# A change to a kernel

A Trainium2 kernel in raw Bass. Each change is traced through the code before it is run; then its result is given, and at the end why.

## The inputs

From the reference program:

~~~python
D_MODEL = 1024
BATCH = 1
SEQ = 512
DEPTH = 2
GRID_W = 64
CTX_LEN = 256
N_MIXERS = 2
GLA_HEADS = 4
GLA_DK = D_MODEL // 2
GLA_DV = D_MODEL
GLA_DK_HEAD = GLA_DK // GLA_HEADS
GLA_DV_HEAD = GLA_DV // GLA_HEADS
GLA_LOW_RANK = 16
GLA_GATE_NORM = 16.0
GLA_CHUNK = 64
ROPE_BASE = 10000.0
NA_HEADS = 16
NA_HEAD_DIM = D_MODEL // NA_HEADS
NA_KH = 8
NA_KW = 16
D_FF = 2816
CONV_W = 3
EPS = 1e-6
BLOCK = 128
MLA_HEADS = 8
MLA_NOPE = 64
MLA_ROPE = 32
MLA_V = 64
MLA_Q_RANK = 384
MLA_KV_RANK = 256
SB_HEADS = 8
SB_DIM = 64
RET_HEADS = 8
RET_DK = 64
RET_DV = 64
BRANCH_WIDTH = 512
N_BRANCH = 3
D_FF_2 = 4 * D_MODEL
IN_SIZES = (MLA_Q_RANK, MLA_KV_RANK, MLA_ROPE,
            SB_HEADS * SB_DIM, SB_HEADS * SB_DIM, SB_HEADS * SB_DIM,
            RET_HEADS * RET_DK, RET_HEADS * RET_DK, RET_HEADS * RET_DV, RET_HEADS * RET_DV,
            N_BRANCH * D_MODEL)
D_IN = sum(IN_SIZES)
_drawn_inputs = setup_inputs
def setup_inputs(seed=0):
    out = dict(first_inputs(seed))
    for name, value in second_inputs(seed + 1).items():
        if name != "x":
            out[name + "_2"] = value
    return out
def setup_inputs(seed=0):
    import zlib
    import numpy as np
    out = dict(_drawn_inputs(seed))
    spreads = {}
    factors = {'norm1_g': 4.853,
     'norm2_g': 4.669,
     'ffn_conv_b': 7.171,
     'gla_a_b': 4.37,
     'gla_norm_g': 8.0,
     'na_rpb': 8.0,
     'norm_mix_g_2': 2.799,
     'mla_q_norm_g_2': 8.0,
     'mla_kv_norm_g_2': 8.0,
     'ret_norm_g_2': 6.805,
     'final_norm_g_2': 8.12,
     'norm_mlp_g_2': 5.118}
    for name, (base, spread) in spreads.items():
        noise = np.random.default_rng([zlib.crc32(name.encode()), seed]).standard_normal(out[name].shape)
        drawn = base * np.exp(spread * noise) if base else spread * noise
        out[name] = __import__('jax').numpy.asarray(drawn.astype(out[name].dtype))
    for name, factor in factors.items():
        out[name] = (out[name] * factor).astype(out[name].dtype)
    return out
~~~

## The kernel

This version passes the check below. Parts that the changes do not touch are left out, as marked.

~~~python
import itertools
import numpy as np
import concourse.bass as bass
from concourse import mybir
ALU = mybir.AluOpType
ACT = mybir.ActivationFunctionType
AX = mybir.AxisListType
F32 = mybir.dt.float32
F32R = mybir.dt.float32r
U8 = mybir.dt.uint8
I32 = mybir.dt.int32
D = 1024
T0, TC, TL = 768, 256, 512
FF = 2816
KB = 1024
# ... lines 16 to 22 left out
ONE = [(0, TL)]
TOK6 = [128 * i for i in range(6)]
TOK4 = [128 * i for i in range(4)]
class Line:
    def __init__(self, e, sem, at, real):
        self.e, self.sem, self.at, self.real, self.n, self.met, self.came = e, sem, at, real, 0, {}, {}
    def did(self, *name):
        self.n += 1
        self.at[name] = (self.sem, self.n)
        return self.sem
    def note(self, *name):
        self.at[name] = (self.sem, self.n)
    def lands(self, sem, *name):
        self.came[sem.name] = self.came.get(sem.name, 0) + 16
        self.at[name] = (sem, self.came[sem.name])
        return sem
    def wait_ge(self, *names):
        if not self.real:
            return
        most = {}
        for name in names:
            sem, value = self.at[name]
            if value > most.get(sem.name, (None, self.met.get(sem.name, 0)))[1]:
                most[sem.name] = (sem, value)
        for sem, value in most.values():
            self.e.wait_ge(sem, value)
            self.met[sem.name] = value
# ... lines 50 to 61 left out
def weight_plan():
    plan, side_at = [], []
    def S(name, idx, k0, kt, cols, banks):
        plan.append((name, idx, k0, kt, tuple(cols), sum(w for _, _, w in cols), tuple(banks)))
# ... lines 66 to 70 left out
    V = (0, 1, 2, 3, 4, 5)
# ... lines 72 to 77 left out
        for _ in range(n):
# ... lines 79 to 81 left out
        side = ada(fill)
        for half in range(2):
# ... lines 84 to 101 left out
    side = ada(FILL_IN)
    for ct in range(8):
# ... lines 104 to 113 left out
    for ct in range(8):
# ... lines 115 to 119 left out
    for ct in range(8):
# ... lines 121 to 123 left out
    for ct in range(8):
        S("na_w_qkv", (0,), 0, 8, plain(128 * ct), next(turn))
    turn = turns(8, 2)
    for ct in range(8, 16):
# ... lines 128 to 131 left out
    for ct in range(8):
# ... lines 133 to 136 left out
        for ct in range(5):
# ... lines 138 to 162 left out
        for ct in range(8):
# ... lines 164 to 169 left out
        for ct in range(8):
            S("w_out_2", (l,), 0, 8, plain(128 * ct), next(turn))
        turn = turns(8, 1)
        for half in range(2):
# ... lines 174 to 185 left out
        at = 0
# ... lines 187 to 226 left out
    for k, half, v in itertools.product(range(2), repeat=3):
# ... lines 228 to 257 left out
def build(nc, A, out):
    sm = small_layout()
    plan, side_at = weight_plan()
# ... lines 261 to 272 left out
    def at(name, shape, dt, off):
        return nc.alloc_sbuf_tensor_at(name, shape, dt, offset=BASE + int(off))
    def ring(name, n, off, shape=(128, TL), dt=F32):
        size = 4 * int(np.prod(shape[1:]))
        full = tuple(slice(None) for _ in shape)
        return [at(f"{name}{i}", list(shape), dt, off + size * i)[full] for i in range(n)]
    P0 = 46 * KB
    oC, oA, oX0, oV, oR, oT = (P0 + x * KB for x in (0, 24, 72, 96, 120, 144))
    SMT = at("small", [128, 448], F32, 0)
# ... lines 282 to 286 left out
    FIX = at("fix", [128, 256], F32, 4 * KB)
    IDENT, ONES = FIX[:, 0:128], FIX[:, 128:256]
    CS = at("cs", [128, 48], F32, 5 * KB)
# ... lines 290 to 293 left out
    PS = [nc.alloc_psum_tensor(f"ps{i}", [128, 512], F32)[:, :] for i in range(8)]
    X = at("x", [128, 8, T0], F32, oC)
    XT, CTX = A["x_t"].rearrange("(k p) t -> p k t", p=128), A["ctx_t"].rearrange("(k p) t -> p k t", p=128)
    def col(name, i=0):
        a, _ = sm[name]
        return SMT[:, a + i:a + i + 1]
# ... lines 300 to 326 left out
    NORM = [(ring(f"nrs{b}_", 1, oV + 8 * KB * b), ring(f"ntr{b}_", 3, oV + 2 * KB + 8 * KB * b)) for b in range(2)]
# ... lines 328 to 395 left out
    def lat(t, k):
        return t[:, k, TC:]
    BH = at("bh", [128, 8, TL], F32R, oA)
    BL = at("bl", [128, 8, TL], F32R, oA + 16 * KB)
    B = Buf(BH, BL)
    TAB = at("tab", [128, 4, TL], F32, oA + 32 * KB)
    C2 = at("c2", [128, 1024], F32, oA + 40 * KB)
# ... lines 403 to 412 stand in the diff
    CQ = at("cq", [128, 5, TL], F32, oX0 + 36 * KB)
    CH = at("ch", [128, 5, TL], F32R, oX0 + 16 * KB)
    CL = at("cl", [128, 5, TL], F32R, oX0 + 26 * KB)
    C = Buf(CH, CL)
    VM = at("vm", [128, 4, 512], F32, W)
    KR = at("kr", [128, TL], F32, W + 8 * KB)[:, :]
# ... lines 419 to 425 left out
    def sv(kt, h=None):
        if h is None:
            return X[:, 2 * kt:2 * kt + 2, 0:256]
        return X[:, 2 * kt + h // 4, 64 * (h % 4):64 * (h % 4) + 64]
# ... lines 430 to 448 left out
    UTMP = ring("utmp", 2, oX0 + 66 * KB)
    UH = at("uh", [128, 16, TL], F32R, oX0)
    UL = at("ul", [128, 16, TL], F32R, oX0 + 32 * KB)
    U = Buf(UH, UL)
    RL = ring("rl", 3, oX0 + 80 * KB)
# ... lines 454 to 459 stand in the diff
    def sb_block(rings, h, x):
# ... lines 461 to 471 left out
    def input_scaled(e, q, k):
        for r, v in enumerate("lc"):
            x, rs = X[:, k, 0:TC] if r else X[:, k, TC:], NORM[r][0][0][:, 0:(TL, TC)[r]]
            q.wait_ge(("rs", "g" + v), ("x_ctx",) if r else ("x_lat", k // 4), ("sq", "x", k, r))
            e.tensor_tensor(x, x, rs, ALU.mult).then_inc(q.did("xr", k, r))
    def fence(name):
        return [(name, n) for n in ("pe", "act", "dve", "pool")]
    def pe_program(q):
# ... lines 480 to 482 left out
        def chunk(name):
            i = next(count)
            assert plan[i][0] == name, (plan[i], name)
            return i
        def bank(b, *by):
            q.wait_ge(*emptied.get(b, ()))
            emptied[b] = by
            return PS[b]
        def lin(name, V, ready, segs, parts=((8, 0),)):
            ps, job = None, None
            for pi, (kt, x0) in enumerate(parts):
                i = chunk(name)
                if ps is None:
                    job = i + len(parts) - 1
                    ps = [PS[b] for b in plan[i][6]]
                q.wait_ge(("hi", i))
                for k in range(kt):
                    q.wait_ge(*ready(x0 + k))
                    for ti, (w, xs) in enumerate(((WHI, V.hi), (WHI, V.lo), (WLO, V.hi))):
                        if ti == 2:
                            q.wait_ge(("lo", i))
                        for si, (p, (c0, n)) in enumerate(zip(ps, segs)):
                            if pi == 0 and k == 0 and ti == 0:
                                bank(plan[i][6][si], ("ev", job, si))
                            m = e.matmul(p[:, 0:n], tiles(w, i)[:, k, :], xs[:, x0 + k, c0:c0 + n],
                                         start=pi == 0 and k == 0 and ti == 0, stop=i == job and k == kt - 1 and ti == 2,
                                         skip_group_check=True)
                m.then_inc(q.did("mm", i))
# ... lines 511 to 525 left out
        def lin_pair(names, V, ready, segs):
            js = [chunk(name) for name in names]
            ps = [[PS[b] for b in plan[i][6]] for i in js]
            for k in range(8):
                for i, p2 in zip(js, ps):
                    if k == 0:
                        for si, b in enumerate(plan[i][6]):
                            bank(b, ("ev", i, si))
                    q.wait_ge(("hi", i), *ready(k))
                    for ti, (w, xs) in enumerate(((WHI, V.hi), (WHI, V.lo), (WLO, V.hi))):
                        if ti == 2:
                            q.wait_ge(("lo", i))
                        for p, (c0, n) in zip(p2, segs):
                            m = e.matmul(p[:, 0:n], tiles(w, i)[:, k, :], xs[:, k, c0:c0 + n],
                                         start=k == 0 and ti == 0, stop=k == 7 and ti == 2, skip_group_check=True)
                    if k == 7:
                        m.then_inc(q.did("mm", i))
        def lin_tok(name, V, ready, chunks, tts, x0=0, beside=None):
            for g in range(chunks):
                i = chunk(name)
                if g == 0:
                    last = i + chunks - 1
                q.wait_ge(("hi", i), ("lo", i))
                for ti, (b, c0) in enumerate(zip(plan[i][6], tts)):
                    p = bank(b, ("ev", last, ti)) if g == 0 else PS[b]
                    for k in range(2):
                        q.wait_ge(*ready(x0 + 2 * g + k))
                        for pi, (w, xs) in enumerate(((WHI, V.hi), (WHI, V.lo), (WLO, V.hi))):
                            m = e.matmul(p, xs[:, x0 + 2 * g + k, c0:c0 + 128], tiles(w, i)[:, k, :],
                                         start=g == 0 and k == 0 and pi == 0,
                                         stop=g == chunks - 1 and k == 1 and pi == 2, skip_group_check=True)
                m.then_inc(q.did("mm", i))
                if beside:
                    beside()
        def square_sum(S, k, n, p, start, stop, r=0, buf=1):
            q.wait_ge(("sq", S, k, r), ("fix",))
            e.matmul(p[:, 0:n], ONES, SQ[buf][:, 0:n], start=start, stop=stop, skip_group_check=True
                     ).then_inc(q.did("sqmm", S, k, r))
        def stats_add(S, k, last, ctx=None):
            if last:
                p = bank(*stats_bank[S])
                q.wait_ge(("sqacc", S, last - 1) if last > 1 else ("sq", S, 0, 0), ("fix",))
                e.matmul(p, ONES, SQ[0], start=True, stop=False, skip_group_check=True).then_inc(q.did("sqmm", S, "acc"))
                square_sum(S, k, TL, p, False, True)
            if ctx is not None:
                if k == 0:
                    bank(7, ("ln", S, 1))
                square_sum(S, k, TC, PS[7], k == 0, k == 7, r=1)
        stats_bank = {}
        def with_stats(S, step, ctx=None, last=True):
            stats_bank[S] = (6, ("ln", S, 0))
            for ct in range(8):
                step(ct)
                if ct:
                    stats_add(S, ct - 1, None, ctx)
            if last:
                stats_add(S, 7, 7, ctx)
# ... lines 583 to 613 left out
        def beside(side, n=1):
# ... lines 615 to 659 left out
        side = ada_beside(FILL_IN)
# ... lines 661 to 663 left out
        for ct in range(2, 8):
# ... lines 665 to 673 left out
        for ct in range(8):
# ... lines 675 to 801 left out
        for _ in outputs(3):
# ... lines 803 to 818 left out
        def conv_ffn(i, segs, side, fill):
# ... lines 820 to 827 left out
            for half in range(2):
# ... lines 829 to 840 left out
                def out_ct(ct):
                    lin("ffn_w_out", YF, y_of, segs, ((8, 0), (3, 8)))
                    if half:
                        next(side, None)
                    else:
# ... lines 846 to 852 stand in the diff
                    q.note("fhalf", i)
# ... lines 854 to 856 left out
        lr = lambda k: [("nl", "nl", k)]
        lin_pair(["na_w_qkv", "na_w_qkv"], H, lr, [SEGL])
        for ct in range(2, 8):
            lin("na_w_qkv", H, lr, [SEGL])
        hr = h_ready("n")
        for ct in range(8, 16):
# ... lines 863 to 902 left out
        with_stats("na", lambda ct: lin("na_w_out", NY, lambda k: [("aol", "na", k)], ONE))
        def tables():
            q.note("end_tabs", "pe")
            for _ in range(4):
# ... lines 907 to 936 stand in the diff
                lin("mla_w_uq_2", C, cr, ONE, ((3, 0),))
                yield
                rotate(4 if g == 0 else 7, ("mq", l, g), PM, QR[g], ("mraw", l, g))
            def m_queries():
                lin("mla_w_uq_2", C, cr, ONE, ((3, 0),))
# ... lines 942 to 962 left out
            def m_values(n):
                j, i = MLA_ITEMS[n]
                o = bank(6, ("aol", f"mla{l}", j)) if i == 0 else PS[6]
                for c in range(i + 1):
                    q.wait_ge(("aT", l, n, 0), ("aT", l, n, 1), ("vm", l, c))
                    for b in range(2):
                        h = 2 * j + b
                        m = e.matmul(o[64 * b:64 * b + 64, 128 * i:128 * i + 128], VM[:, c, 64 * h:64 * h + 64],
                                     m_tile(MPT, n, b)[:, 128 * c:128 * c + 128], start=c == 0, stop=c == i,
                                     skip_group_check=True)
# ... lines 973 to 1116 left out
            last = last_tiles()
# ... lines 1118 to 1131 left out
            for half in range(2):
                for jj in range(16):
                    if half == 0 and jj < 2:
                        if jj:
                            lin_pair(["w_up_2", "w_up_2"], B, ur, ONE)
# ... lines 1137 to 1142 stand in the diff
                    with_stats(f"mlp{l}", down)
                else:
                    for ct in range(8):
                        down(ct)
                    q.note("uhalf", l)
        q.note("end_mlp2", "pe")
    def act_program(q):
# ... lines 1150 to 1153 left out
        last = [-1]
        def high_half():
            j = last[0] = next(made)
            q.wait_ge(("raw", j), *([("mm", j - NS)] if j >= NS else []), *([("gom", 3, 1, 1)] if 0 < j - CORE < 3 else []))
            e.activation(flat(WHI, j), raw(j), ACT.Copy).then_inc(q.did("hi", j))
        def chunk(name, held=0, until=N):
            i = next(count)
            assert plan[i][0] == name, (plan[i], name)
            while last[0] < min(i - held + LOOK, until - 1, N - 1):
                high_half()
            return i
        def ln_exp():
            if table[0] != "lnexp":
                e.preload_act_table_set("natural_log_exp_and_others")
                table[0] = "lnexp"
        def other_table(f):
            table[0] = f
        def norm_high(N_, stats, si, srcs, hi_of, mem, free, wid=D, bias=None, rbank=6):
            (rs,), tr = mem
            n = hi_of(0).shape[-1] if len(hi_of(0).shape) == 2 else TL
            ln_exp()
            q.wait_ge(("sqmm", stats, srcs - 1, si), ("small",), *free)
            e.activation(rs[:, 0:n], PS[rbank][:, 0:n], ACT.Ln, scale=1.0 / wid, bias=col("eps")
                         ).then_inc(q.did("ln", stats, si))
            q.wait_ge(("ln", stats, si))
            e.activation(rs[:, 0:n], rs[:, 0:n], ACT.Exp, scale=-0.5).then_inc(q.did("rs", N_))
            for k in range(srcs):
                t = tr[k % 3][:, 0:n]
                if len(hi_of(k).shape) == 3:
                    t = t.rearrange("p (r c) -> p r c", r=8)
                q.wait_ge(("nt", N_, k), *free)
                if bias is None:
                    e.activation(hi_of(k), t, ACT.Copy).then_inc(q.did("nh", N_, k))
                else:
                    e.activation(hi_of(k), t, ACT.Identity, bias=bias(k)).then_inc(q.did("nh", N_, k))
                if k:
                    yield
            yield
# ... lines 1192 to 1197 left out
        def square(S, k, r, src, buf, *ready):
            q.wait_ge(*ready)
            n = src.shape[-1]
            e.activation(SQ[buf][:, 0:n], src, ACT.Square).then_inc(q.did("sq", S, k, r))
        sq_by = [[], []]
# ... lines 1203 to 1210 left out
        def with_stats(S, step, ctx=False, high=None):
            def srcs(ct):
                own = [(lat(X, ct), [("x", S, ct, 0)])]
                return own + [(X[:, ct, 0:TC], [("x", S, ct, 1)])] if ctx else own
            for ct in range(8):
                step(ct)
                if ct:
                    stats_square(S, ct - 1, 7, srcs(ct - 1))
# ... lines 1219 to 1224 stand in the diff
        q.wait_ge(("cs_zero",))
        e.activation(CS[:, 0:16].rearrange("p (k v) -> p v k", v=2), SMT[:, ca:ca + 16].rearrange("p (v k) -> p v k", v=2),
                     ACT.Silu).then_inc(q.did("cs"))
        def input_squares(r, ks):
            for k in ks:
                q.wait_ge(*([("x_ctx",)] if r else [("x_lat", k // 4)]))
                e.activation(SQX[r][k], X[:, k, 0:TC] if r else lat(X, k), ACT.Square).then_inc(q.did("sq", "x", k, r))
        def input_rms(r):
            rs = NORM[r][0][0][:, 0:(TL, TC)[r]]
# ... lines 1234 to 1257 left out
        def evac_qk(i, ct):
            for si, (c0, n) in enumerate(HALF):
                q.wait_ge(("mm", i), *f0)
                e.activation((Qt if ct < 4 else Kt)[:, ct % 4, c0:c0 + n], PS[plan[i][6][si]][:, 0:n], ACT.Copy,
                             scale=128.0 ** -0.5 if ct < 4 else 1.0).then_inc(q.did("ev", i, si))
            q.note("qk", ct)
        pair = [chunk("gla_w_in", n) for n in range(2)]
        for ct, i in enumerate(pair):
            evac_qk(i, ct)
        for ct in range(2, 8):
# ... lines 1268 to 1299 left out
        for ct in range(8):
# ... lines 1301 to 1355 left out
        for _ in new:
# ... lines 1357 to 1391 left out
        for _ in outputs(3):
# ... lines 1393 to 1400 left out
        def conv_ffn(i, segs, mixer, side, fill):
# ... lines 1402 to 1405 left out
            else:
                for _ in norm_high("f1l", mixer, 0, 8, lambda k: lat(AH, k), FNORM[0], f + [("acol", 1, 1)],
                                   bias=lambda k: mod(1, 3, 0, k)):
# ... lines 1409 to 1425 left out
            for half in range(2):
# ... lines 1427 to 1436 left out
                def out_ct(ct):
# ... lines 1438 to 1446 stand in the diff
        conv_ffn(0, SEGS, "gla", iter(()), iter(()))
# ... lines 1448 to 1451 left out
        def n_norm(r, dst):
            for _ in norm_high("n" + "lc"[r], "ffn0", r, 8, dst, NNORM[r], f + [("acol", 1, 0)],
                               bias=lambda k: mod(1, 0, r, k), rbank=6 + r):
# ... lines 1455 to 1461 left out
        pair = [chunk("na_w_qkv", n) for n in range(2)]
        third = chunk("na_w_qkv")
        for ct, i in enumerate(pair + [third]):
# ... lines 1465 to 1468 left out
        for ct in range(3, 8):
            evac_q(chunk("na_w_qkv"), ct)
        for ct in range(8):
# ... lines 1472 to 1508 left out
        def tables():
            q.note("end_tabs", "act")
            for n in range(2):
# ... lines 1512 to 1517 left out
                e.activation(RR, RR, ACT.Abs).then_inc(q.did("rabs", n))
                q.wait_ge(("rabs", n))
                e.activation(TAB[:, 2 * n, :], RR, ACT.Sin, bias=col("hpi"), scale=-1.0).then_inc(q.did("cos", n))
                yield
        conv_ffn(1, [SEGL], "na", tables(), iter(()))
        def in_place(N_, stats, f):
            ln_exp()
            q.wait_ge(("sqmm", stats, 7, 0), *f)
            e.activation(PRS, PS[6], ACT.Ln, scale=1.0 / D, bias=col("eps")).then_inc(q.did("ln", stats, 0))
# ... lines 1527 to 1553 stand in the diff
                    stats_square(f"kv{l}", ct - 4, 1, [(CQ[:, ct - 1, :], [("cq", l, ct - 1)])])
                if ct == 4:
                    for _ in norm_high(f"q{l}", f"q{l}", 0, 3, lambda k: CH[:, k, :], BNORM, f, 384, rbank=6):
                        pass
            for _ in norm_high(f"kv{l}", f"kv{l}", 0, 2, lambda k: CH[:, 3 + k, :], BNORM, [("nl", f"q{l}", 2)], 256, rbank=7):
# ... lines 1559 to 1570 stand in the diff
                e.activation(QR[g], PS[7], ACT.Copy, scale=96.0 ** -0.5).then_inc(q.did("ev", i, 0))
                q.note("mraw", l, g)
            def m_queries(j):
                i = chunk("mla_w_uq_2")
                q.wait_ge(("mm", i), *(f2 if j < 2 else [("as", l, 4 * j - 5)]))
                e.activation(QN[j % 2], PS[7], ACT.Copy, scale=96.0 ** -0.5).then_inc(q.did("ev", i, 0))
# ... lines 1577 to 1607 left out
            for ti, b in enumerate(plan[i][6]):
                q.wait_ge(("mm", i), *f2)
                e.activation(VM[:, ti, :], PS[b], ACT.Copy).then_inc(q.did("ev", i, ti))
# ... lines 1611 to 1613 left out
            for n in range(16 + 4):
                if n >= 4:
                    m_values(n - 4)
                if n < 16:
                    m_weights(n)
                if 0 <= n - 2 < 16:
                    m_turn(n - 2)
                if n == 16:
                    sb_queries(0)
                if n == 17:
                    sb_keys(0)
                j, i = divmod(n, 4)
# ... lines 1626 to 1726 left out
            last_ = last_tiles()
# ... lines 1728 to 1748 left out
            def out_ct(ct):
# ... lines 1750 to 1762 left out
            pair = [chunk("w_up_2", n) for n in range(2)]
# ... lines 1764 to 1767 left out
            q.wait_ge(("sqmm", f"out{l}", 7, 0), ("small",), *f)
            e.activation(URS, PS[6], ACT.Ln, scale=1.0 / D, bias=col("eps")).then_inc(q.did("ln", f"out{l}", 0))
            q.wait_ge(("ln", f"out{l}", 0))
            e.activation(URS, URS, ACT.Exp, scale=-1.0).then_inc(q.did("urs", l))
            for half in range(2):
                for jj in range(0 if half else 2, 16):
                    evac_u(third if (half, jj) == (0, 2) else chunk("w_up_2"), jj, half)
# ... lines 1775 to 1782 stand in the diff
        q.note("end_mlp2", "act")
        in_place("fin2", "mlp1", fence("end_mlp2"))
    def dve_program(q):
        e = q.e
        count = itertools.count()
        last = [-1]
        def low_half():
            j = last[0] = last[0] + 1
            q.wait_ge(("hi", j), *([("mm", j - NS)] if j >= NS else []), *([("gom", 3, 1, 1)] if 0 < j - CORE < 3 else []))
            e.tensor_tensor(flat(WLO, j), raw(j), flat(WHI, j).bitcast(F32), ALU.subtract).then_inc(q.did("lo", j))
        def chunk(name, held=0, until=N):
            i = next(count)
            assert plan[i][0] == name, (plan[i], name)
            while last[0] < min(i - held + LOOK, until - 1, N - 1):
                low_half()
            return i
        def norm_low(N_, stats, srcs, x_of, scale, hi_of, lo_of, mem, free, bias=None):
# ... lines 1800 to 1807 left out
                    e.tensor_tensor(lo_of(k), tile(k), hi_of(k).bitcast(F32), ALU.subtract).then_inc(q.did("nl", N_, k))
# ... lines 1809 to 1849 left out
        def beside(side, n=1):
# ... lines 1851 to 1860 left out
            e.tensor_tensor(lat(AL, k), NORM[0][1][k % 3], lat(AH, k).bitcast(F32), ALU.subtract).then_inc(q.did("nl", "gl", k))
# ... lines 1862 to 1905 left out
        side = ada_beside(FILL_IN)
# ... lines 1907 to 1910 left out
        for ct in range(2, 8):
# ... lines 1912 to 1917 left out
        for _ in range(8):
# ... lines 1919 to 1921 left out
        for ct in range(8):
# ... lines 1923 to 2036 left out
        def add_res(S, ct, i, part, psi, c0, n, ev, *ready, perm=False):
# ... lines 2038 to 2041 left out
            q.wait_ge(("mm", ev[1]), ("mod", i, 2 * part + 1), *ready)
            e.scalar_tensor_tensor(x, p, mod(i, part, 0 if c0 >= TC else 1, ct), x, ALU.mult, ALU.add).then_inc(q.did(*ev))
            q.note("x", S, ct, ev[2])
        def gla_out(ct):
            i = chunk("gla_w_out")
            for si, (c0, n) in enumerate(SEGS):
                add_res("gla", ct, 0, 2, PS[plan[i][6][si]], c0, n, ("ev", i, si),
# ... lines 2049 to 2054 stand in the diff
            if i == 0:
                norm_two("f0", 0, 1, FNORM, f, lambda k, r: [("x", mixer, 7, 1)])
            else:
                for _ in norm_low("f1l", None, 8, lambda k: (lat(X, k), [("x", mixer, 7, 0)]),
# ... lines 2059 to 2081 left out
                    e.tensor_tensor(c, c, PS[plan[iv][6][si]][:, 0:w], ALU.mult).then_inc(q.did("ev", iv, si))
# ... lines 2083 to 2085 left out
            for half in range(2):
# ... lines 2087 to 2100 left out
                for ct in range(8):
                    chunk("ffn_w_out")
                    c = chunk("ffn_w_out")
# ... lines 2104 to 2112 stand in the diff
                scale_cols(1, 1)
        conv_ffn(0, SEGS, "gla", iter(()), ada_beside(FILL_FFN))
# ... lines 2115 to 2133 left out
        for _ in range(5 + 16):
# ... lines 2135 to 2164 left out
        for ct in range(8):
            i = chunk("na_w_out")
            add_res("na", ct, 1, 2, PS[plan[i][6][0]], TC, TL, ("ev", i, 0), perm=True)
        def tables():
# ... lines 2169 to 2174 left out
            for n, iname in enumerate(("inv_mla", "inv_ret")):
# ... lines 2176 to 2183 left out
                for s, (c, src) in enumerate(((-C1, ANG), (-C2_, RR), (-float(C3), RR))):
                    q.wait_ge(("tb", n, 2 + s))
                    e.scalar_tensor_tensor(RR, KKt, c, src, ALU.mult, ALU.add).then_inc(q.did("tb", n, 3 + s))
                q.wait_ge(("tb", n, 5))
                e.tensor_scalar(RR, RR, 3.1415925, -3.1415925, ALU.min, ALU.max).then_inc(q.did("ang", n))
# ... lines 2189 to 2192 left out
        def in_place(N_, S, gname):
            for k in range(8):
# ... lines 2195 to 2201 stand in the diff
        def add_x(S, ct, i):
            x = lat(X, ct)
            q.wait_ge(("mm", i))
            e.tensor_tensor(x, PS[plan[i][6][0]], x, ALU.add).then_inc(q.did("ev", i, 0))
            q.note("x", S, ct, 0)
# ... lines 2207 to 2221 stand in the diff
                                      BNORM, f):
                        pass
            for _ in norm_low(f"kv{l}", None, 2, lambda k: (CQ[:, 3 + k, :], [("cq", l, 3 + k)]),
                              lambda k: col("kv_norm", 2 * l + k), lambda k: CH[:, 3 + k, :], lambda k: CL[:, 3 + k, :],
                              BNORM, [("nl", f"q{l}", 2)]):
# ... lines 2227 to 2234 stand in the diff
            def m_rope(g):
                chunk("mla_w_uq_2")
# ... lines 2237 to 2239 left out
                e.tensor_tensor(QR[g], QR[g], TMP[0], ALU.add).then_inc(q.did("mq", l, g))
            def m_keys(j):
                i = chunk("mla_w_ukv_2")
                q.wait_ge(("mm", i), *(f2 if j < 2 else [("as", l, 4 * j - 5)]))
                e.tensor_copy(KN[j % 2], PS[plan[i][6][0]]).then_inc(q.did("ev", i, 0))
# ... lines 2245 to 2272 left out
            for n in range(16 + 4):
# ... lines 2274 to 2283 left out
                    next(rope, None)
                if j < 3 and i == 1:
# ... lines 2286 to 2291 stand in the diff
                for x, kts in enumerate(SBT):
                    w = sum(TL - 128 * kt for kt in kts)
# ... lines 2294 to 2325 left out
            def ret_rotate(j, n):
                name, dst, b = (("rq", RQ), ("rk", RK))[n] + (n if j else 6 + n,)
                free = f if j < 2 else [("rs", l, j - 2, 2)]
# ... lines 2329 to 2403 left out
                    e.tensor_tensor(o, PS[plan[i][6][0]], G[m % 2], ALU.mult).then_inc(q.did("ev", i, 0))
# ... lines 2405 to 2431 left out
                e.tensor_tensor(t, PS[plan[i][6][0]], URS, ALU.mult).then_inc(q.did("ev", i, 0))
# ... lines 2433 to 2441 left out
            for half in range(2):
                for jj in range(0 if half else 2, 16):
                    if (half, jj) != (0, 2):
                        chunk("w_up_2")
                    evac_u(jj, half)
# ... lines 2447 to 2458 stand in the diff
        for k in range(4, 8):
            input_scaled(e, q, k)
        q.note("end_norm0", "pool")
        for ct in range(8):
            x = (Qt if ct < 4 else Kt)[:, ct % 4, TC:]
            q.wait_ge(("ropemm", ct), ("cg",))
            e.tensor_tensor(x, x, COS, ALU.mult).then_inc(q.did("rcos", ct))
# ... lines 2466 to 2481 left out
        e.memset(X[:, 6, 0:256], 0.0).then_inc(q.did("nzero"))
        square_sums("na", 7)
# ... lines 2484 to 2490 stand in the diff
            e.tensor_tensor(src, src, cos, ALU.mult).then_inc(q.did("rotc", *name))
# ... lines 2492 to 2566 left out
        for _ in range(2):
            side()
        load(lat4(X, 0), XT[:, 0:4, :], "x_lat", 0)
        for _ in range(2):
            side()
        load(lat4(X, 4), XT[:, 4:8, :], "x_lat", 1)
        for _ in range(2):
            side()
        load(X[:, :, 0:TC], CTX, "x_ctx")
        for _ in range(6):
            side()
        weights(1)
        for _ in range(4):
# ... lines 2580 to 2657 left out
    plan, _ = weight_plan()
    flat = np.empty(sum(128 * c[3] * c[5] for c in plan), f)
    at = 0
    for name, idx, k0, kt, cols, w, _ in plan:
        W = srcs[name][idx]
# ... lines 2663 to 2675 left out
    sm = small_layout()
    small = np.zeros((128, sm["_n"]), f)
# ... lines 2678 to 2737 left out
~~~

## The check

Each version is built for the chip and then run in the instruction-level simulator with its race detector on. The run must end, and the outputs must be finite and agree with the reference within bounds. A version can fail by a data race, a semaphore race, a deadlock, NaN or inf, wrong values, a read of memory that it has not written, or a refusal by the build. The simulator fills memory that was never written with NaN and refuses most reads of bytes that still belong to an earlier tile.

## Change 1, to the kernel above

~~~diff
--- before.py
+++ after.py
@@ -403,10 +403,15 @@
     PM, PR, CAUSAL, STRICT, SNEG, NTRI, NONES, BONES = (C2[:, 128 * i:128 * i + 128] for i in range(8))
     COSM, SINM, COSR, SINR = (TAB[:, i, :] for i in range(4))
     GR = ring("gr2_", 2, oA + 44 * KB)
-    POSI = at("posi", [128, TL], I32, oA)
-    POSF, ANG, KKt, RR = ring("rt", 4, oA + 2 * KB)
-    PRS = at("prs", [128, TL], F32, oT)[:, :]
     W = oR
+    POSI = at("posi", [128, TL], I32, W + 30 * KB)
+    POSF, ANG, KKt, RR = ring("rt", 4, W + 32 * KB)
+    PRS, BRS = ring("prs", 2, oX0 + 44 * KB)
+    MS = ring("ms", 2, W + 22 * KB)
+    FG = at("fg", [128, 8], F32, 5 * KB + 704)
+    BRC = at("brc", [128, 8], F32, 5 * KB + 736)
+    SQF = [X[:, 2 * i:2 * i + 2, 0:256] for i in range(2)]
+    BTR = ring("bt", 2, oA + 44 * KB)
     BNORM = (ring("brs", 1, W + 18 * KB), ring("btr", 3, W + 20 * KB))
     YS = [Buf(at(f"y{n}h", [128, 4, TL], F32R, oX0 + 16 * KB * i), at(f"y{n}l", [128, 4, TL], F32R, oX0 + 16 * KB * i + 8 * KB))
           for i, n in enumerate("abc")]
@@ -454,6 +459,11 @@
     NA_ITEMS = [(j, i) for j in range(8) for i in range(4)]
     KIND = (0, 1, 1, 2)
     MLA_ITEMS = [(j, i) for j in range(4) for i in range(4)]
+    TABLE_STEPS = (1, 1, 2, 2, 1, 1, 0, 0)
+    def entry_gain(l, k):
+        return col("norm_mix", 8 + k) if l else FG[:, k:k + 1]
+    def halved(ap):
+        return ap.rearrange("p (a k) -> p a k", a=2)
     def sb_sp(h):
         a, b = SP1[2 * h % 4], SP1[(2 * h + 1) % 4]
         return {0: SP0[h % 2], 1: a, 2: b[:, 0:256], 3: b[:, 256:384]}
@@ -846,7 +856,7 @@
                         beside(fill, 2)
                 if half:
                     beside(fill)
-                    with_stats(S, out_ct, True if i == 0 else None)
+                    with_stats(S, out_ct, True if i == 0 else None, last=i == 0)
                 else:
                     for ct in range(8):
                         out_ct(ct)
@@ -907,30 +917,39 @@
                 yield
         conv_ffn(1, [SEGL], tables(), iter(()))
         q.note("end_block1", "pe")
-        for k in range(8):
-            if k == 0:
-                bank(7, ("ln", "x2", 0))
-            square_sum("x2", k, TL, PS[7], k == 0, k == 7, 0, k % 2)
         def rotate(b, name, P, src, *ready):
             p = bank(b, ("rot0", *name))
             q.wait_ge(*ready, ("c2",))
             e.matmul(p, P, src, start=True, stop=True, skip_group_check=True).then_inc(q.did("rotmm", *name))
         for l in range(2):
             q.note(f"end_mlp{l}", "pe")
-            br = lambda k: [("nl", f"b{l}", k)]
+            br, bu = lambda k: [("nl", f"b{l}", k)], lambda k: [("nl", f"bu{l}", k)]
             q.note(f"end_bnorm{l}", "pe")
             stats_bank[f"q{l}"] = (6, ("ln", f"q{l}", 0))
             stats_bank[f"kv{l}"] = (7, ("ln", f"kv{l}", 0))
-            lin_pair(["w_in_2", "w_in_2"], B, br, ONE)
-            stats_add(f"q{l}", 0, None)
+            lin_pair(["w_in_2", "w_in_2"], B, bu, ONE)
+            stats_add("mlp0" if l else "ffn1", 7, 7)
+            if l == 0:
+                p = bank(7, ("ms",))
+                q.wait_ge(("sqacc", "fin", 6))
+                e.matmul(halved(p), ONES, SQF[0], start=True, stop=False, skip_group_check=True)
+                q.wait_ge(("sqf", 7))
+                e.matmul(halved(p), ONES, SQF[1], start=False, stop=True, skip_group_check=True).then_inc(q.did("sqfmm"))
             for ct in range(2, 6):
-                lin("w_in_2", B, br, ONE)
+                lin("w_in_2", B, bu, ONE)
+                if ct == 3:
+                    p = bank(7, ("rc", l))
+                    q.wait_ge(("br", l))
+                    for t in range(4):
+                        m = e.matmul(p[:, 2 * t:2 * t + 2], BRS[:, 128 * t:128 * t + 128], IDENT[:, 0:2], start=True, stop=True,
+                                     skip_group_check=True)
+                    m.then_inc(q.did("rcmm", l))
                 if ct < 4:
                     stats_add(f"q{l}", ct - 1, 2 if ct == 3 else None)
                 else:
                     stats_add(f"kv{l}", ct - 4, 1 if ct == 5 else None)
             q.note(f"end_latent{l}", "pe")
-            lin_tok("w_in_2", B, br, 4, TOK4)
+            lin_tok("w_in_2", B, bu, 4, TOK4)
             rotate(6, ("kr", l), PM, KR, ("cq", l, 5))
             cr = lambda k: [("nl", f"q{l}", k) if k < 3 else ("nl", f"kv{l}", k - 3)]
             def m_rope(g):
@@ -1137,6 +1156,8 @@
                             stats_add(f"out{l}", 7, 7)
                         continue
                     lin("w_up_2", B, ur, ONE)
+                if half:
+                    q.note("upped", l)
                 def down(ct):
                     lin("w_down_2", U, lambda k: [("ul", l, half, k)], ONE, ((8, 0), (8, 8)))
                 if half:
@@ -1219,6 +1240,12 @@
             if high:
                 high(7)
             stats_square(S, 7, 7, srcs(7))
+        def entry_high(l, S, k, free):
+            q.wait_ge(("x", S, k, 0), ("fg",), *free)
+            e.activation(BH[:, k, :], lat(X, k), ACT.Copy, scale=entry_gain(l, k)).then_inc(q.did("nh", f"bu{l}", k))
+            if l == 0:
+                q.wait_ge(*([("sqacc", "fin", k - 1)] if k > 1 else []))
+                e.activation(SQF[k > 0], halved(lat(X, k)), ACT.Square, scale=col("final_g", k)).then_inc(q.did("sqf", k))
         ca = sm["c"][0]
         other_table("silu")
         q.wait_ge(("small",))
@@ -1438,9 +1465,12 @@
                     chunk("ffn_w_out")
                     chunk("ffn_w_out")
                     if half:
-                        next(side, None)
+                        for _ in range(TABLE_STEPS[ct]):
+                            next(side, None)
+                        if i and ct:
+                            entry_high(0, "ffn1", ct - 1, fence("end_tabs"))
                 if half:
-                    with_stats(f"ffn{i}", out_ct, i == 0)
+                    with_stats(f"ffn{i}", out_ct, i == 0, high=(lambda k: entry_high(0, "ffn1", k, [])) if i else None)
                 else:
                     for ct in range(8):
                         out_ct(ct)
@@ -1527,27 +1557,32 @@
             q.wait_ge(("ln", stats, 0))
             e.activation(PRS, PRS, ACT.Exp, scale=-0.5).then_inc(q.did("rs", N_))
         q.note("end_block1", "act")
-        in_place("fin1", "ffn1", fence("end_block1"))
-        for k in range(8):
-            square("x2", k, 0, lat(X, k), k % 2, *sq_by[k % 2], ("x", "x2", k))
-            sq_by[k % 2] = [("sqmm", "x2", k, 0)]
+        def entry_rms(l):
+            S = "mlp0" if l else "ffn1"
+            rs = BRS if l else PRS
+            ln_exp()
+            q.wait_ge(("sqmm", S, 7, 0), *f)
+            e.activation(rs, PS[6], ACT.Ln, scale=1.0 / D, bias=col("eps")).then_inc(q.did("ln", S, 0))
+            q.wait_ge(("ln", S, 0))
+            if l == 0:
+                e.activation(MS[0], rs, ACT.Exp, scale=-1.0).then_inc(q.did("ms0"))
+            e.activation(rs, rs, ACT.Exp, scale=-0.5).then_inc(q.did("br", 1) if l else q.did("prs"))
+            if l == 0:
+                q.wait_ge(("ms",))
+                e.activation(BRS, MS[1], ACT.Ln, scale=1.0 / D, bias=col("eps")).then_inc(q.did("br0"))
+                q.wait_ge(("br0",))
+                e.activation(BRS, BRS, ACT.Exp, scale=-0.5).then_inc(q.did("br1"))
         for l in range(2):
             q.note(f"end_mlp{l}", "act")
             f = fence(f"end_mlp{l}")
-            for _ in norm_high(f"b{l}", "mlp0" if l else "x2", 0, 8, lambda k: BH[:, k, :], BNORM, f, rbank=6 if l else 7):
-                pass
             q.note(f"end_bnorm{l}", "act")
             f = fence(f"end_bnorm{l}")
-            def evac_c(i, ct):
-                q.wait_ge(("mm", i), *f)
-                e.activation(CQ[:, ct, :] if ct < 5 else KR, PS[plan[i][6][0]], ACT.Copy).then_inc(q.did("ev", i, 0))
-                q.note("cq", l, ct)
-            pair = [chunk("w_in_2", n) for n in range(2)]
-            for ct, i in enumerate(pair):
-                evac_c(i, ct)
+            for n in range(2):
+                chunk("w_in_2", n)
+            entry_rms(l)
             stats_square(f"q{l}", 0, 2, [(CQ[:, 0, :], [("cq", l, 0)])])
             for ct in range(2, 6):
-                evac_c(chunk("w_in_2"), ct)
+                chunk("w_in_2")
                 if ct < 4:
                     stats_square(f"q{l}", ct - 1, 2, [(CQ[:, ct - 1, :], [("cq", l, ct - 1)])])
                 else:
@@ -1559,12 +1594,20 @@
                 pass
             q.note(f"end_latent{l}", "act")
             f2 = fence(f"end_latent{l}")
+            def b_high(i, k):
+                q.wait_ge(("nt", f"b{l}", k), ("mm", i))
+                e.activation(BH[:, k, :], BTR[k % 2], ACT.Copy).then_inc(q.did("nh", f"b{l}", k))
             for g in range(4):
                 i = chunk("w_in_2")
+                if g:
+                    b_high(i - 1, 2 * g - 2)
+                    b_high(i - 1, 2 * g - 1)
             for ti, b in enumerate(plan[i][6]):
-                q.wait_ge(("mm", i), *f)
-                e.activation(sv(ti), PS[b].rearrange("p (a k) -> p a k", a=2), ACT.Copy).then_inc(q.did("ev", i, ti))
+                q.wait_ge(("mm", i), ("rc", l), *f)
+                e.activation(sv(ti), halved(PS[b]), ACT.Copy, scale=BRC[:, 2 * ti:2 * ti + 1]).then_inc(q.did("ev", i, ti))
                 q.note("sv", l, ti)
+            b_high(i, 6)
+            b_high(i, 7)
             def m_rope(g):
                 i = chunk("mla_w_uq_2")
                 q.wait_ge(("mm", i), *f2)
@@ -1775,8 +1818,10 @@
                 def down(ct):
                     chunk("w_down_2")
                     chunk("w_down_2")
+                    if half and l == 0 and ct:
+                        entry_high(1, "mlp0", ct - 1, [("upped", 0)])
                 if half:
-                    with_stats(f"mlp{l}", down)
+                    with_stats(f"mlp{l}", down, high=None if l else lambda k: entry_high(1, "mlp0", k, []))
                 else:
                     for ct in range(8):
                         down(ct)
@@ -2049,6 +2094,13 @@
                         ("x2_ctx", ct // 4) if si else ("x2_lat", ct // 4))
         for ct in range(8):
             gla_out(ct)
+        def entry_low(l, k):
+            q.wait_ge(("nh", f"bu{l}", k))
+            e.scalar_tensor_tensor(BL[:, k, :], lat(X, k), entry_gain(l, k), BH[:, k, :].bitcast(F32), ALU.mult, ALU.subtract
+                                   ).then_inc(q.did("nl", f"bu{l}", k))
+        q.wait_ge(("small",))
+        e.tensor_tensor(FG[:, :], SMT[:, sm["final_g"][0]:sm["final_g"][0] + 8], SMT[:, sm["norm_mix"][0]:sm["norm_mix"][0] + 8],
+                        ALU.mult).then_inc(q.did("fg"))
         def conv_ffn(i, segs, mixer, side, fill):
             q.note(f"end_mix{i}", "dve")
             f = fence(f"end_mix{i}")
@@ -2104,9 +2156,14 @@
                     for si, (c0, w) in enumerate(segs):
                         add_res(f"ffn{i}" if half else f"ffnh{i}", ct, i, 5, PS[plan[c][6][si]], c0, w, ("ev", c, si))
                     if half:
-                        next(side, None)
+                        for _ in range(TABLE_STEPS[ct]):
+                            next(side, None)
+                        if i and ct:
+                            entry_low(0, ct - 1)
                     else:
                         beside(fill, 2)
+            if i == 1:
+                entry_low(0, 7)
             if i == 0:
                 beside(fill)
                 scale_cols(1, 0)
@@ -2195,7 +2252,6 @@
                 q.wait_ge(("rs", N_))
                 e.scalar_tensor_tensor(lat(X, k), lat(X, k), col(gname, k), PRS, ALU.mult, ALU.mult).then_inc(q.did("x", S, k))
         q.note("end_block1", "dve")
-        in_place("fin1", "x2", "final_g")
         def rotate(b, name, src, cos, sin, tmp, *free):
             q.wait_ge(("rotmm", *name), ("cos", 1), *free)
             e.tensor_tensor(tmp, PS[b], sin, ALU.mult).then_inc(q.did("rot0", *name))
@@ -2207,15 +2263,25 @@
         for l in range(2):
             q.note(f"end_mlp{l}", "dve")
             f = fence(f"end_mlp{l}")
-            for _ in norm_low(f"b{l}", None, 8, lambda k: (lat(X, k), []), lambda k: col("norm_mix", 8 * l + k),
-                              lambda k: BH[:, k, :], lambda k: BL[:, k, :], BNORM, f):
-                pass
             q.note(f"end_bnorm{l}", "dve")
             f = fence(f"end_bnorm{l}")
-            for n in range(2):
-                chunk("w_in_2", n)
+            def evac_c(i, ct):
+                q.wait_ge(("mm", i), ("br", l), *f)
+                e.tensor_tensor(CQ[:, ct, :] if ct < 5 else KR, PS[plan[i][6][0]], BRS, ALU.mult).then_inc(q.did("ev", i, 0))
+                q.note("cq", l, ct)
+            pair = [chunk("w_in_2", n) for n in range(2)]
+            if l == 0:
+                q.wait_ge(("sqfmm",), ("ms0",))
+                e.tensor_tensor(MS[1], PS[7], MS[0], ALU.mult).then_inc(q.did("ms"))
+                q.wait_ge(("br1",), ("prs",))
+                e.tensor_tensor(BRS, BRS, PRS, ALU.mult).then_inc(q.did("br", 0))
+            for ct, i in enumerate(pair):
+                evac_c(i, ct)
             for ct in range(2, 6):
-                chunk("w_in_2")
+                evac_c(chunk("w_in_2"), ct)
+                if ct == 3:
+                    q.wait_ge(("rcmm", l))
+                    e.tensor_copy(BRC[:, :], PS[7][:, 0:8]).then_inc(q.did("rc", l))
                 if ct == 4:
                     for _ in norm_low(f"q{l}", None, 3, lambda k: (CQ[:, k, :], [("cq", l, k)]),
                                       lambda k: col("q_norm", 3 * l + k), lambda k: CH[:, k, :], lambda k: CL[:, k, :],
@@ -2227,8 +2293,22 @@
                 pass
             q.note(f"end_latent{l}", "dve")
             f2 = fence(f"end_latent{l}")
-            for _ in range(4):
+            def b_low(k):
+                q.wait_ge(("br", l), *([("nl", f"b{l}", k - 2)] if k >= 2 else []))
+                e.scalar_tensor_tensor(BTR[k % 2], lat(X, k), entry_gain(l, k), BRS, ALU.mult, ALU.mult
+                                       ).then_inc(q.did("nt", f"b{l}", k))
+                if k:
+                    b_rest(k - 1)
+            def b_rest(k):
+                q.wait_ge(("nh", f"b{l}", k))
+                e.tensor_tensor(BL[:, k, :], BTR[k % 2], BH[:, k, :].bitcast(F32), ALU.subtract
+                                ).then_inc(q.did("nl", f"b{l}", k))
+            for g in range(4):
                 chunk("w_in_2")
+                if g:
+                    b_low(2 * g - 2)
+                    b_low(2 * g - 1)
+            b_low(6)
             rotate(6, ("kr", l), KR, COSM, SINM, TMP[1], *f2)
             q.wait_ge(("rot0", "kr", l), ("rotc", "kr", l))
             e.tensor_tensor(KR, KR, TMP[1], ALU.add).then_inc(q.did("kr", l))
@@ -2286,6 +2366,14 @@
                     m_keys(j + 1)
                 if j < 3 and i == 2:
                     chunk("mla_w_uq_2")
+                if n == 1:
+                    b_low(7)
+                if n == 2:
+                    b_rest(7)
+                if l == 0 and 4 <= n < 12:
+                    q.wait_ge(("nt", "b0", n - 4))
+                    e.scalar_tensor_tensor(lat(X, n - 4), lat(X, n - 4), col("final_g", n - 4), PRS, ALU.mult, ALU.mult
+                                           ).then_inc(q.did("x", "x2", n - 4))
             q.note(f"end_mla{l}", "dve")
             f = fence(f"end_mla{l}")
             def sb_scores(h):
@@ -2447,12 +2535,19 @@
                 for ct in range(8):
                     chunk("w_down_2")
                     add_down(f"mlp{l}" if half else f"mlph{l}", ct, chunk("w_down_2"), 8 * half + ct)
+                    if half and l == 0 and ct:
+                        entry_low(1, ct - 1)
+            if l == 0:
+                entry_low(1, 7)
         q.note("end_mlp2", "dve")
         in_place("fin2", "out", "final_norm")
     def pool_program(q):
         e = q.e
-        def square_sums(S, last_):
+        def square_sums(S, last_, fin=False):
             for k in range(1, last_):
+                if fin:
+                    q.wait_ge(("sqf", k), ("sqf", 0), *([("sqacc", "fin", k - 1)] if k > 1 else []))
+                    e.tensor_tensor(SQF[0], SQF[0], SQF[1], ALU.add).then_inc(q.did("sqacc", "fin", k))
                 q.wait_ge(("sq", S, k, 0), ("sq", S, 0, 0), *([("sqacc", S, k - 1)] if k > 1 else []))
                 e.tensor_tensor(SQ[0], SQ[0], SQ[1], ALU.add).then_inc(q.did("sqacc", S, k))
         e.memset(CS[:, :], 0.0).then_inc(q.did("cs_zero"))
@@ -2484,7 +2579,7 @@
         q.note("end_mix1", "pool")
         pads(1)
         q.note("end_tabs", "pool")
-        square_sums("ffn1", 7)
+        square_sums("ffn1", 7, True)
         q.note("end_block1", "pool")
         def rotate(name, src, cos):
             q.wait_ge(("rotmm", *name), ("cos", 1))
~~~

### Trace

1. Hunks in order.
- Buffers: POSI and the "rt" ring move to W+30K/32K; PRS and BRS go to oX0+44K/46K; new MS, FG, BRC, SQF (context columns of X), BTR.
- Helpers: TABLE_STEPS, `entry_gain`, `halved`.
- PE ffn: `with_stats(S, out_ct, ..., last=i == 0)`.
- PE second block: the x2 sums go; `stats_add("mlp0" if l else "ffn1", 7, 7)` is added after the `bu` pair (bank 6), with "sqfmm" and "rcmm" on bank 7.
- PE MLP: `q.note("upped", l)`.
- ACT: `entry_high`, `entry_rms`, `b_high`, and a scaled `sv` copy.
- DVE: FG, `entry_low`, `evac_c`, `b_low`, `b_rest`, and a deferred x2 update.
- Pool: `square_sums(..., True)` adds SQF.

2. Are the names for `bu0` written before use? ACT `entry_high(0, "ffn1", ct - 1, ...)` runs for ct 1..7, giving k = 0..6, and `high(7)` gives k = 7, each incrementing ("nh","bu0",k). DVE `entry_low` waits on that and gives ("nl","bu0",k) for k = 0..6, then `entry_low(0, 7)`. FG is written once before `conv_ffn(0...)`, and ACT waits ("fg",). The chain is complete.

3. Does SQF accumulate in order? k=0 writes SQF[0]; k=1 writes SQF[1]; k=2 waits ("sqacc","fin",1), so Pool has consumed SQF[1] first. Pool runs k = 1..6. PE reads SQF[0] after ("sqacc","fin",6), and SQF[1] after ("sqf",7). Each 256+256 view is 512 columns, one bank. This is covered by `q.wait_ge(*([("sqacc", "fin", k - 1)] if k > 1 else []))`.

4. Can l=0 hang at its entry? PE: pair on `bu0`, then `stats_add("ffn1",7,7)`. Because of `last=i == 0`, this is the only final call for ffn1. ACT waits ("sqmm","ffn1",7,0), does Ln, ms0 and prs, then waits ("ms",). DVE waits ("sqfmm",) and ("ms0",), then gives "ms"; ACT gives br0 and br1; DVE gives ("br",0). PE's bank 7 for "rcmm" waits its new emptier ("rc",0)'s predecessor ("ms",). No cycle appears here.

5. Does PRS survive until the deferred update? PRS is oX0+44K to 46K. CQ starts at oX0+36K with 5 slices of 512*4 = 2048 bytes, ending at 46K, so CQ[:,4,:] is 44K to 46K. These are the same bytes. `evac_c` at ct=4 writes CQ[:, 4, :] on DVE after ("br",0), and later `scalar_tensor_tensor(lat(X, n - 4), ..., PRS, ...)` for n = 4..11 reads what is by then a latent, not a reciprocal root. No printed line writes PRS again in between. That read is of bytes that by then belong to CQ. This is a fault within l=0.

6. Now l=1. Which calls produce the final mlp0 sum on PE? At the end of l=0's MLP the unchanged line is `with_stats(f"mlp{l}", down)`, and the definition has `last=True`, so it ends with `stats_add("mlp0", 7, 7)`. At the top of l=1 the new line calls `stats_add("mlp0" if l else "ffn1", 7, 7)`, the same sum a second time. ffn1 received `last=False`; mlp0 did not.

7. What does the first call leave? `p = bank(*stats_bank[S])` with `(6, ("ln", "mlp0", 0))` records `emptied[6] = (("ln","mlp0",0),)`. Its `square_sum` increments the PE semaphore, and `did` stores `self.at[("sqmm","mlp0",7,0)] = (sem, n1)`.

8. What does the second call do? It enters `bank(6, ...)`. If nothing took bank 6 in between, `q.wait_ge(*emptied.get(b, ()))` is a wait for ("ln","mlp0",0). If the w_in_2 pair took bank 6, that earlier `bank` call makes the same wait. Either way PE meets that wait before the second square_sum, whose `did` stores the same key with n2 > n1.

9. Which value does ACT wait for, n1 or n2? `wait_ge` returns unless `real`, and names are read across programs (PE waits on ACT names made in a program traced elsewhere), so the table must be filled by a pass that emits no waits. At the end of such a pass the key holds n2. The code that drives the passes is left out, but a PE program traced whole before ACT's also leaves n2. Thus `q.wait_ge(("sqmm", S, 7, 0), *f)` in `entry_rms(1)` asks the PE semaphore for n2.

10. Who signals ("ln","mlp0",0)? Only the Ln in `entry_rms(1)`, placed after that wait. The old `norm_high(f"b{l}", "mlp0"...)`, which also made it, is removed, and it waited on the only sum there was. So PE waits for ACT's Ln before reaching n2, and ACT waits for n2 before the Ln.

11. Could `met` suppress either wait? PE would need to have met a higher ACT count earlier, and ACT a higher PE count, both of which lie after the cycle. Neither can have been met by this point. The waits are emitted on both queues.

12. Remaining places. `b_low`/`b_high` alternate BTR[k % 2] with ("nl", b, k-2) before reuse: k=2 waits nl 0, and k=7 waits nl 5. `b_high(i - 1, 2g-2)` waits the earlier chunk's ("mm"), so the BH slices that chunk read are free. BRC is read under ("rc", l). The DVE `MS[1] = PS[7]*MS[0]` has one PSUM input, and the Trainium skill's PSUM page allows at most one such tensor input. The matmul on IDENT columns into PS[7] is fp32 with two output columns at distinct offsets. Whether POSI's new place is free during the second FFN half depends on lines left out.

13. Weighing: PRS over CQ[4] is a fault in l=0, and it too comes before outputs are compared. The circular wait at the entry of l=1 is met on every schedule, and the run never gets to that comparison. The forecast is a hang: PE at bank 6 for ("ln","mlp0",0), ACT at ("sqmm","mlp0",7,0).

Verdict before the run: it deadlocks (chance of passing: 3 in 100).

### Result

The version deadlocked.

~~~text
DeadlockException: Deadlock detected!
simulate(): machine quiescent with 53 timeline(s) still parked — deadlock:
  core 0 I-1016: parked on SemWait { wait: SyncWait { sync_type: semaphore, id: 102, ant_name: Some("dve_done"), wait_mode: sem_ge_imm, wait_value: Some(1290), wait_reg: None }, receive_overhead_ns: 0 }
  core 0 I-11386: parked on SemWait { wait: SyncWait { sync_type: semaphore, id: 100, ant_name: Some("pe_done"), wait_mode: sem_ge_imm, wait_value: Some(769), wait_reg: None }, receive_overhead_ns: 35 }
  core 0 I-22291: parked on SemWait { wait: SyncWait { sync_type: semaphore, id: 101, ant_name: Some("act_done"), wait_mode: sem_ge_imm, wait_value: Some(1064), wait_reg: None }, receive_overhead_ns: 29 }
[cut]
~~~

## Trying a fix

The cut message shows parked waits on `dve_done` 1290, `pe_done` 769 and `act_done` 1064, without naming the waiting engines. A cycle already exists at l=0. ACT calls `b_high(i, 7)`, waiting for ("nt","b0",7), before any query work. DVE gives that name only in `b_low(7)` at n == 1, behind `m_keys(j + 1)`. Its `chunk` calls `low_half`, which waits for a further ("hi", j) that ACT makes only in a chunk after `b_high(i, 7)`. The line under `if n == 1:` set it off. DVE must supply k=7 before its next chunk; right after `b_low(6)`, all it needs comes without MLA work. The repeated mlp0 sum of steps 6 to 10 would stop l=1, and PRS is overwritten as step 5 found; both are mended, PRS by a holding tile.

~~~diff
--- before.py
+++ after.py
@@ -408,4 +408,5 @@
     POSF, ANG, KKt, RR = ring("rt", 4, W + 32 * KB)
     PRS, BRS = ring("prs", 2, oX0 + 44 * KB)
+    PRT = at("prt", [128, TL], F32, W + 30 * KB)[:, :]
     MS = ring("ms", 2, W + 22 * KB)
     FG = at("fg", [128, 8], F32, 5 * KB + 704)
@@ -1162,5 +1163,5 @@
                     lin("w_down_2", U, lambda k: [("ul", l, half, k)], ONE, ((8, 0), (8, 8)))
                 if half:
-                    with_stats(f"mlp{l}", down)
+                    with_stats(f"mlp{l}", down, last=l == 1)
                 else:
                     for ct in range(8):
@@ -1560,5 +1561,5 @@
         def entry_rms(l):
             S = "mlp0" if l else "ffn1"
-            rs = BRS if l else PRS
+            rs = BRS if l else PRT
             ln_exp()
             q.wait_ge(("sqmm", S, 7, 0), *f)
@@ -2275,5 +2276,5 @@
                 e.tensor_tensor(MS[1], PS[7], MS[0], ALU.mult).then_inc(q.did("ms"))
                 q.wait_ge(("br1",), ("prs",))
-                e.tensor_tensor(BRS, BRS, PRS, ALU.mult).then_inc(q.did("br", 0))
+                e.tensor_tensor(BRS, BRS, PRT, ALU.mult).then_inc(q.did("br", 0))
             for ct, i in enumerate(pair):
                 evac_c(i, ct)
@@ -2292,4 +2293,7 @@
                               BNORM, [("nl", f"q{l}", 2)]):
                 pass
+            if l == 0:
+                q.wait_ge(("prs",), ("nl", "kv0", 1))
+                e.tensor_copy(PRS, PRT).then_inc(q.did("prs_kept"))
             q.note(f"end_latent{l}", "dve")
             f2 = fence(f"end_latent{l}")
@@ -2310,4 +2314,6 @@
                     b_low(2 * g - 1)
             b_low(6)
+            b_low(7)
+            b_rest(7)
             rotate(6, ("kr", l), KR, COSM, SINM, TMP[1], *f2)
             q.wait_ge(("rot0", "kr", l), ("rotc", "kr", l))
@@ -2367,10 +2373,6 @@
                 if j < 3 and i == 2:
                     chunk("mla_w_uq_2")
-                if n == 1:
-                    b_low(7)
-                if n == 2:
-                    b_rest(7)
                 if l == 0 and 4 <= n < 12:
-                    q.wait_ge(("nt", "b0", n - 4))
+                    q.wait_ge(("nt", "b0", n - 4), ("prs_kept",))
                     e.scalar_tensor_tensor(lat(X, n - 4), lat(X, n - 4), col("final_g", n - 4), PRS, ALU.mult, ALU.mult
                                            ).then_inc(q.did("x", "x2", n - 4))
~~~

`b_low(7)` now needs only ("nl","b0",5) and the ACT copies for k=6 and k=7, so ACT reaches its MLA chunks. Each statistic gets one final sum. PRT holds the reciprocal root until the latent in CQ[:, 4, :] is dead. The risks lie in lines left out: something may use W+30K during the latent phase or oX0+44K during MLA, or the `tables()` steps may interlock with `entry_low`. These keep the forecast moderate. Chance of passing: 58 in 100.

The patched version passed the check.

The run confirms that the patched version ends and passes the check; it was not run on a chip. One sentence of the fix text needs a correction: the ACT copy for k=7 is what `b_rest(7)` waits for, not `b_low(7)`, which must give ("nt","b0",7) before that copy can start. Moving `b_low(7)` and `b_rest(7)` cures the stop in l = 0 and gives up their overlap with the first attention items. Moving ACT's `b_high(i, 7)` into the item loop was another possible place. The `mlp0` and PRS hunks are not proven alone. The forecast guessed at left-out uses of W+30K and oX0+44K.

## Why change 1 failed

The rule comes from the code: ACT and DVE each run their waits in order, and DVE's `low_half()` waits `("hi", j)`, which ACT's own `high_half()` makes. Before the change both engines finished the `b` norm before the first `chunk("w_in_2")`, so no handover of a slice straddled the later look-ahead.

The PRS overlap has a rule too: a tile placed over another by offset holds its value only until the other is written. The Trainium skill's hang page lists unsatisfiable semaphore waits as a cause, so a chip would hang too (not run).

The trace in hindsight. The forecast of a deadlock was right, but by a wrong cause: the run stops in l = 0, before the cycle of steps 6 to 11. That cycle follows from the printed code if step 9 holds, and `last=l == 1` removes it; it was not run alone.

Step 13 is false: "The circular wait at the entry of l=1 is met on every schedule"; it is never reached. The two waits that step 13 names as the stop are for the same reason not where this run hangs. Step 12 checked the BTR order but not where `b_low(7)` stands.

Step 5's overlap holds. The patched version keeps the root in PRT at W+30K and copies it to PRS before `end_latent0`. The overlap's effect on values was not run. Step 9 rested on left-out driver code.

To carry over. When a converted slice is handed between two in-order engines, place both ends against every other wait between them, here the weight look-ahead in `chunk`. Check this in the first layer before a later one.
